# A change to a kernel

A Trainium2 kernel in raw Bass. Each change is traced through the code before it is run; then its result is given, and at the end why.

## The inputs

From the reference program:

~~~python
D_MODEL = 1024
BATCH = 1
SEQ = 128
DEPTH = 2
DEC_BATCH = 1
DEC_SEQ = 512
PAST_LEN = 128
GRID_W = 64
Q_BLOCK = 128
HEAD_DIM = 64
ROPE_BASE = 10000.0
EPS = 1e-6
NEG_INF = -1e30
A_HEADS = 4
A_QK = 32
A_V = 64
B_HEADS = 4
B_KV = 2
WINDOW = 128
C_HEADS = 4
C_KV = 2
D_HEADS = 4
D_Q_LORA = 256
D_KV_LORA = 128
D_NOPE = 64
D_ROPE = 32
D_V = 64
D_QK = D_NOPE + D_ROPE
N_BRANCH = 4
BRANCH_W = 256
PEER_HEADS = 8
PEER_KEYS = 128
PEER_EXPERTS = PEER_KEYS * PEER_KEYS
PEER_QDIM = 256
PEER_HALF = PEER_QDIM // 2
PEER_TOPK = 16
PEER_CHUNK = 128
IN_SIZES = (A_HEADS * 2 * A_QK, A_HEADS * 2 * A_QK, A_HEADS * A_V,
            B_HEADS * HEAD_DIM, B_KV * HEAD_DIM, B_KV * HEAD_DIM,
            C_HEADS * HEAD_DIM, C_KV * HEAD_DIM, C_KV * HEAD_DIM,
            D_Q_LORA, D_KV_LORA, D_ROPE, N_BRANCH * D_MODEL)
IN_COLS = sum(IN_SIZES)
kernel_name = 'hybrid_diffusion_prefix_trunk_step'
~~~

The reference program's inputs, by name, type and shape:

~~~text
x_prompt: float32 [1, 128, 1024]
x_sample: float32 [1, 512, 1024]
c: float32 [1, 1024]
cache_a_k: float32 [1, 2, 128, 4, 2, 32]
cache_a_v: float32 [1, 2, 128, 4, 64]
cache_b_k: float32 [1, 2, 128, 2, 64]
cache_b_v: float32 [1, 2, 128, 2, 64]
cache_c_k: float32 [1, 2, 128, 2, 64]
cache_c_v: float32 [1, 2, 128, 2, 64]
cache_d_ckv: float32 [1, 2, 128, 128]
cache_d_krope: float32 [1, 2, 128, 32]
c_ctx: float32 [1024]
ada_w: float32 [2, 1024, 6144]
ada_b: float32 [2, 6144]
norm1_g: float32 [2, 1024]
norm2_g: float32 [2, 1024]
w_in: float32 [2, 1024, 6304]
a_lam: float32 [2, 4, 32]
a_qk_g: float32 [2, 2, 32]
a_subln_g: float32 [2, 64]
b_sink: float32 [2, 4]
b_qk_g: float32 [2, 2, 64]
c_qk_g: float32 [2, 2, 64]
d_qnorm_g: float32 [2, 256]
d_kvnorm_g: float32 [2, 128]
w_d_qb: float32 [2, 256, 384]
w_d_kvb: float32 [2, 128, 512]
d_qk_g: float32 [2, 2, 96]
w_branch: float32 [2, 4, 256, 1024]
w_out: float32 [2, 1024, 1024]
peer_wq: float32 [2, 1024, 2048]
peer_subkeys: float32 [2, 8, 2, 128, 128]
peer_u: float32 [2, 16384, 1024]
peer_v: float32 [2, 16384, 1024]
~~~

## The kernel

This version passes the check below. Parts that the changes do not touch are left out, as marked.

~~~python
import math
from contextlib import ExitStack
import numpy as np
import concourse.bass as bass
from concourse import mybir
F32 = mybir.dt.float32
F32R = mybir.dt.float32r
U32 = mybir.dt.uint32
ALU = mybir.AluOpType
ACT = mybir.ActivationFunctionType
AX = mybir.AxisListType
P = 128
D = 1024
DC = D // P
DEPTH = 2
LAT, CTX, PAST = 512, 128, 128
TOK = LAT + CTX
# ... lines 18 to 26 left out
SCALE = {"A": A_QK ** -0.5, "B": HD ** -0.5, "C": HD ** -0.5, "D": D_QK ** -0.5}
PH, PK, TOPK = 8, 128, 16
SUB = 2 * PH
E1 = PK
AHEAD, BESIDE = 8, 4
# ... lines 32 to 51 stand in the diff
N_SPLIT = len(SPLIT_NO)
G_ADAB, G_N1, G_N2 = 0, 96, 112
G_AQ, G_AK, G_BQ, G_BK, G_CQ, G_CK = range(128, 134)
G_QA, G_CKV, G_DQ, G_DK, G_SUB = 134, 136, 137, 138, 139
G_LAM, G_SINK, G_LINIT, G_LREST = 140, 268, 272, 273
G_ALL = 274
# ... lines 58 to 62 left out
class Arena:
    def __init__(self, tensor, start, size):
        self.tensor, self.at, self.end = tensor, start, size
    def take(self, *dims):
        n = int(np.prod(dims))
        ap = self.tensor[:, self.at:self.at + n]
        self.at += n
        assert self.at <= self.end, (self.at, self.end)
        if len(dims) == 2:
            ap = ap.rearrange("p (a b) -> p a b", a=dims[0])
        if len(dims) == 3:
            ap = ap.rearrange("p (a b c) -> p a b c", a=dims[0], b=dims[1])
        return ap
# ... lines 76 to 81 left out
def build(nc, xT, csT, consts, trig, vecs, ada, wfm, wv, wdq, wkv, wgate, wout, wq, subk, uT, vtab,
# ... lines 83 to 100 left out
    with ExitStack() as ctx:
        def sb(name, shape, dt=F32):
            return ctx.enter_context(nc.sbuf_tensor(name, shape, dt))
        def sem(name):
            return ctx.enter_context(nc.semaphore(name))
# ... lines 106 to 109 left out
        WR = sb("WR", [P, RING, SLOT])
        CN = sb("CN", [P, C_ALL])
        GN = sb("GN", [P, G_ALL])
        MD = sb("MD", [P, 96])
        CS = sb("CS", [P, 16])
# ... lines 115 to 117 left out
        with nc.sbuf_tensor("AR", [P, AF], F32) as AR:
# ... lines 119 to 123 left out
        PS = ctx.enter_context(nc.psum_tensor("PS", [P, 8, 512], F32))
        PF = PS[:, :, :].rearrange("p a b -> p (a b)")
        def bank(b, n=512, parts=P):
            return PF[0:parts, 512 * b:512 * b + n]
        def halved(base):
            return PF[:, base:base + 1024].rearrange("p (a b) -> p a b", a=2)[:, :, 0:TOK // 2]
# ... lines 130 to 133 left out
        rot96 = CN[0:D_QK, C_RD:C_RD + D_QK]
        ident = CN[:, C_ID:C_ID + P]
        band = {"prev": CN[:, C_PREV:C_PREV + P], "next": CN[:, C_NEXT:C_NEXT + P]}
        iota = CN[:, C_IOTA:C_IOTA + P]
# ... lines 138 to 144 stand in the diff
        MX, NM_, SU, RC, ES = (SM[:, 104 + 8 * i:112 + 8 * i] for i in range(5))
        a = Arena(AR, 0, AF)
        KT = a.take(5, KEYS)
        KR = a.take(KEYS)
        DK = a.take(HEADS, KEYS)
        QT = a.take(6, TOK)
        DQ = a.take(HEADS, TOK)
        QA = a.take(2, TOK)
        VT = a.take(KTILES, 512)
        VD = a.take(KTILES, 256)
        shared = a.at
        q_ = Arena(AR, shared, AF)
        HF = HT[:, :, :].rearrange("p a b -> p (a b)")
        TG = HF[:, 0:6 * LAT].rearrange("p (a b) -> p a b", a=6)
        SQX = HF[:, 6 * LAT:6 * LAT + TOK]
        YB, SQ, YN = q_.take(2, KEYS), q_.take(2, KEYS), q_.take(2, LAT)
        RST = q_.take(KEYS)
        STD = VD.rearrange("p a b -> p (a b)").rearrange("p (a b) -> p a b", a=2)
# ... lines 163 to 168 stand in the diff
        u_ = Arena(AR, shared, AF)
        HSQ, HSTD, HRS = u_.take(2, TOK), u_.take(2, TOK), u_.take(2, TOK)
        g_ = Arena(AR, 0, shared)
        YS, SG, GM = g_.take(DC, TOK), g_.take(2, TOK), g_.take(2, TOK)
        n_ = Arena(AR, 0, AF)
        NSQ, NSTD, NRS = n_.take(DC, TOK), n_.take(TOK), n_.take(TOK)
        p_ = Arena(AR, 0, AF)
        PQ, SK, SS = p_.take(SUB, TOK), p_.take(SUB, PK), p_.take(2, SUB * PK)
        p_ = Arena(AR, 0, AF)
        V1, I1, I1F = p_.take(SUB, TOPK), p_.take(SUB, TOPK), p_.take(SUB, TOPK)
        CV, CI, CM, CE = p_.take(PH, TOPK), p_.take(PH, TOPK), p_.take(PH, TOPK), p_.take(PH, TOPK)
        CA, CB, CAF, CBF = p_.take(PH, TOPK), p_.take(PH, TOPK), p_.take(PH, TOPK), p_.take(PH, TOPK)
        EW = p_.take(3, P)
        EWT = p_.take(3, P)
        CSUM, CRC = p_.take(PH), p_.take(PH)
        HOT = p_.take(2, 8, P)
        GB = p_.take(P, P)
        AS = p_.take(2, TOK)
        S1, S2 = (HF[:, 2048 * i:2048 * (i + 1)] for i in range(2))
        AC = HT
        bar, layer_free = sem("phase_ends"), sem("layer_free")
# ... lines 190 to 196 stand in the diff
        yn_ready, rot_ready, t1_ready, rope_done = sem("normed"), sem("rotated"), sem("cos_part"), sem("rope_done")
        v_out = sem("v_out")
        st_out = sem("states_out")
        s_ready, nm_ready, exp_done, p_ready = sem("scores"), sem("neg_max"), sem("exp_done"), sem("probs")
        t_ready, pt_ready, pv_done, o_done = sem("probs_turned"), sem("probs_t_out"), sem("pv_done"), sem("heads_out")
        sub_sq, sub_ss, sub_std = sem("sub_squares"), sem("sub_sums"), sem("sub_std")
        g_ready, sg_ready, gm_free = sem("gate_ready"), sem("sigmoid_ready"), sem("gated")
        wo_done, q_done = sem("residual_added"), sem("peer_q_out")
        sc_ready, s_evac, cm_ready, ce_ready, tk_ready = (sem(n) for n in (
            "sub_scores", "sub_scores_out", "chosen_minus_max", "chosen_exp", "choice_ready"))
        tr_ready, ewt_ready, hot_ready, gmm_done, g_evac, gd_out = (sem(n) for n in (
            "choice_turned", "choice_t_out", "one_hots", "gates_spread", "gates_copied", "gates_stored"))
        ht_ready, hs_ready, hh_ready, hr_ready = sem("h_scaled"), sem("h_shifted"), sem("h_high"), sem("h_parts")
        hi_ready, split = sem("high_parts"), sem("blocks_split")
        ss_out, ss_in = [sem(f"sub_scores_stored{k}") for k in range(2)], sem("sub_scores_in")
        uh_ready, vh_ready, u_split, v_split = (sem(n) for n in ("u_high", "v_high", "u_split", "v_split"))
        u_in = [sem(f"u_in{k}") for k in range(2)]
        v_in, g_in = [sem(f"v_in{k}") for k in range(2)], [sem(f"g_in{k}") for k in range(2)]
        u_used, ge_done, h_ready, o_ready, ac_done = (sem(n) for n in (
            "u_used", "gelu_done", "gated_gelu", "expert_sums", "expert_sums_added"))
        a_out, a_in = ([sem(f"{n}{k}") for k in range(2)] for n in ("activations_stored", "activations_in"))
        y_out = sem("y_out")
# ... lines 219 to 230 left out
        def phase_end(eng, l, n):
            eng.drain().then_inc(bar, 1)
# ... lines 233 to 236 left out
        def qcols(t):
            return slice(P * t, P * t + P)
        block = ctx.enter_context(nc.Block())
        @block.sync
        def _(sp):
            sp.dma_start(CN[:, :], consts).then_inc(c_in, 16)
            sp.dma_start(CS[:, :], csT).then_inc(c_in, 16)
            sp.dma_start(XT[:, :, :], xT).then_inc(x_in, 16)
            def load(l, n, dst, src):
                sp.wait_ge(w_used, l * BLOCKS + (n + 1))
                sp.dma_start(dst, src).then_inc(w_in[n % RING], 16)
# ... lines 248 to 260 stand in the diff
                sp.dma_start(TG[:, :, :], trig).then_inc(l_in, 16)
                sp.dma_start(KT[:, :, LAT:NEWK], cache_k[l]).then_inc(l_in, 16)
                sp.dma_start(KR[0:D_ROPE, LAT:NEWK], cache_kr[l]).then_inc(l_in, 16)
                sp.dma_start(VT[:, 4, :], cache_v[l]).then_inc(l_in, 16)
                for n in range(RING, N_FM):
                    load(l, B_FM + n, WR[:, (B_FM + n) % RING, 0:D], wfm[l, n])
                for n in range(N_V):
# ... lines 268 to 276 stand in the diff
                        sp.dma_start(WR[:, k, 0:SLOT], wgate[l, i * RING + k]).then_inc(w_in[k], 16)
                for n in range(N_WOUT):
                    load(l, B_WOUT + n, WR[:, (B_WOUT + n) % RING, 0:D], wout[l, n])
                for n in range(N_WQ):
# ... lines 281 to 283 left out
                    load(l, B_WQ + n, WR[:, (B_WQ + n) % RING, 0:D], wq[l, n])
                def load_u(i, step, n):
                    sp.wait_ge(u_split, l * E1 + i * step + (n + 1))
                    sp.dma_start(WR[:, n % 2, 0:D], uT[l, i * step + n]).then_inc(u_in[n % 2], 16)
                def load_v(i, m, tile):
                    sp.wait_ge(v_split, l * E1 + i * 4 + (m + 1))
                    sp.dma_start(WR[:, 2 + m % 2, 0:D], vtab[l, i * 4 + tile]).then_inc(v_in[m % 2], 16)
                def pair(rows, i, k, tile):
                    return rows[bass.ds(i * 4 + (tile + k), 2)].rearrange("a b t -> b a t")
                sp.wait_ge(w_used, l * BLOCKS + (BLOCKS + RING))
# ... lines 294 to 298 left out
                def late(i, first, last):
                    for k in range(4):
# ... lines 301 to 304 left out
                        if k % 2 == 0:
                            sp.wait_ge(o_ready, l * (4 * E1) + i * 16 + (4 * first + 4 * k + 8))
                            sp.dma_start(GT[:, k:k + 2, :], pair(gates, i, k, first + EARLY)).then_inc(g_in[k // 2], 16)
# ... lines 308 to 323 left out
        def _(pe):
            for _ in range(RING):
                pe.nop().then_inc(w_used, 1)
            for _ in range(2):
                pe.nop().then_inc(u_used, 1)
            for _ in range(16):
                pe.nop().then_inc(o_ready, 1)
            for _ in range(2):
                pe.nop().then_inc(gmm_done, 1)
# ... lines 333 to 352 left out
            def weights(l, n):
                pe.wait_ge(w_in[n % RING], l * (16 * PER_SLOT[n % RING]) + 16 * (loads(n) + 1))
                return WR[:, n % RING, :]
            def norm(l, which):
                for c in range(DC):
                    pe.wait_ge(sq_ready, l * (2 * DC) + (which * DC + c + 1))
                    last = both(cols(0), ones, lambda lo, hi: NSQ[:, c, lo:hi], c == 0, c == DC - 1)
                last.then_inc(ss_ready, 1)
            def project(l, n):
# ... lines 362 to 365 left out
                if kind == "dq":
# ... lines 367 to 373 left out
                    last.then_inc(w_used if j == HEADS - 1 else pj_ready, 1)
                elif kind == "dk":
                    w = weights(l, B_KV)
                    both(cols(base, D_QK), w[:, j * D_QK:(j + 1) * D_QK], lambda lo, hi: KT[:, 4, lo:hi], True, False, KEYS)
                    both(cols(base, D_QK), sel_kr, lambda lo, hi: KR[0:D_ROPE, lo:hi], False, True, KEYS).then_inc(pj_ready, 1)
                else:
# ... lines 380 to 385 left out
                    last.then_inc(w_used, 1)
# ... lines 387 to 400 left out
            def rotate(l, n):
# ... lines 402 to 410 left out
                pe.matmul(bank(6, LAT, parts), m, YN[0:parts, r % 2, :], start=True, stop=True).then_inc(rot_ready, 1)
            def values(l):
                pe.wait_ge(y_ready, l * NI + N_FM)
                for n in range(N_V):
# ... lines 415 to 422 left out
                    last.then_inc(w_used, 1)
            def d_values(l):
# ... lines 425 to 429 left out
                last.then_inc(w_used, 1)
            def scores(l, u):
                br, j, t, hh = units[u]
                h = 2 * j + hh
                for g in maps_of[u]:
                    if g >= 2:
                        pe.wait_ge(exp_done, l * NM + (g - 1))
                    if br == "A":
                        f = 2 * h + maps[g][1]
                        rows = slice(32 * (f % 4), 32 * (f % 4) + 32)
                        q, k = QT[rows, f // 4, qcols(t)], KT[rows, f // 4, :]
                    elif br == "D":
                        q, k = DQ[0:D_QK, h, qcols(t)], DK[0:D_QK, h, :]
                    else:
                        rows = slice(64 * (h // 2), 64 * (h // 2) + 64)
                        b = 2 if br == "B" else 4
                        q, k = QT[rows, b + h % 2, qcols(t)], KT[rows, 2 if br == "B" else 3, :]
                    at = 1024 * (g % 2)
                    for lo, hi in key_spans(br, t):
# ... lines 449 to 462 stand in the diff
            def weigh(l, u):
                br, j, t, hh = units[u]
                h = 2 * j + hh
                pe.wait_ge(pt_ready, l * NU + (u + 1))
                if hh == 0 and u >= 4:
                    pe.wait_ge(o_done, l * (NU // 2) + (u // 2 - 1))
                v = {"A": lambda kt: VT[:, kt, 64 * h:64 * h + 64],
                     "B": lambda kt: VT[:, kt, 256 + 64 * (h // 2):320 + 64 * (h // 2)],
                     "C": lambda kt: VT[:, kt, 384 + 64 * (h // 2):448 + 64 * (h // 2)],
                     "D": lambda kt: VD[:, kt, 64 * h:64 * h + 64]}[br]
                tiles = key_tiles(br, t)
                out = PF[64 * hh:64 * hh + 64, 3072 + 512 * (u // 2 % 2):3072 + 512 * (u // 2 % 2) + P]
                for i, kt in enumerate(tiles):
                    last = pe.matmul(out, v(kt), PT[:, u % 2, P * i:P * i + P], start=i == 0, stop=i == len(tiles) - 1)
                last.then_inc(pv_done, 1)
# ... lines 478 to 496 stand in the diff
                        values(l)
                    if s < NI:
                        if items[s] == ("dk", 0):
                            pe.wait_ge(l_in, l * 96 + 80)
# ... lines 501 to 505 left out
                        rotate(l, s - 2)
                d_values(l)
                phase_end(pe, l, 1)
                for s in range(NU + 3):
# ... lines 510 to 516 stand in the diff
                for j in range(2):
                    pe.wait_ge(sub_sq, l * 2 + (j + 1))
                    both(cols(1024 * j), grp64, lambda lo, hi: HSQ[:, j, lo:hi], True, True).then_inc(sub_ss, 1)
                phase_end(pe, l, 3)
                with pe.Fori(0, DC) as i:
                    for k in range(4):
                        pe.wait_ge(w_in[k], l * (16 * PER_SLOT[k]) + i * 16 + 16 * (loads(B_GATE + k) + 1))
                        pe.wait_ge(gm_free, l * N_GATE + i * 4 + (k + 1))
                        pe.wait_ge(split, l * N_SPLIT + i * 4 + (SPLIT_NO[B_GATE] + k + 1))
                        for c in range(DC):
                            last = split_product(half_cols(1024 * (k % 2)), lambda w, c: UR[:, (SPLIT_NO[B_GATE] + k) % 2, w, c * P:(c + 1) * P],
                                                 c, c == 0, c == DC - 1, of_h, EVEN)
                        last.then_inc(g_ready, 1)
                        for e in range(2):
                            last = both(cols(2048 + 1024 * (k % 2)), WR[:, k, D + e * P:D + (e + 1) * P],
                                        lambda lo, hi: OUT[:, 2 * k + e, lo:hi], e == 0, e == 1)
                        last.then_inc(w_used, 1)
                pe.wait_ge(gm_free, l * N_GATE + (N_GATE + 2))
                for n in range(N_WOUT):
                    w = weights(l, B_WOUT + n)
                    if n >= 2:
                        pe.wait_ge(wo_done, l * N_WOUT + (n - 1))
# ... lines 539 to 541 left out
                    last.then_inc(w_used, 1)
# ... lines 543 to 545 left out
                for n in range(N_WQ):
                    part = halves(l, B_WQ + n)
                    if n >= 4:
                        pe.wait_ge(q_done, l * N_WQ + (n - 3))
# ... lines 550 to 553 left out
                    last.then_inc(w_used, 1)
                pe.wait_ge(q_done, l * N_WQ + N_WQ)
# ... lines 556 to 619 left out
        def _(act):
            for _ in range(2):
                act.nop().then_inc(ge_done, 1)
                act.nop().then_inc(g_evac, 1)
            for k in range(2):
                act.nop().then_inc(a_out[k], 16)
            act.wait_ge(c_in, 32)
            nc.scalar.activation(SM[:, 144:160], CS[:, :], ACT.Sigmoid).then_inc(cs_sig, 1)
            act.wait_ge(x_in, 16)
            def norm(l, which):
                for c in range(DC):
                    nc.scalar.activation(NSQ[:, c, :], XT[:, c, :], ACT.Square).then_inc(sq_ready, 1)
                act.wait_ge(ss_ready, l * 2 + (which + 1))
                nc.scalar.activation(NSTD, PF[:, 0:TOK], ACT.Sqrt, bias=eps, scale=1.0 / D).then_inc(std_ready, 1)
            def high_h(l, which):
                for c in range(DC + 1):
                    if c < DC:
                        act.wait_ge(ht_ready, l * (2 * DC) + (which * DC + c + 1))
# ... lines 638 to 641 left out
                    if c >= 1:
                        act.wait_ge(hs_ready, l * (2 * DC) + (which * DC + c))
                        nc.scalar.copy(HR[:, 0, c - 1, :], HT[:, c - 1, :]).then_inc(hh_ready, 1)
            def used(l, n):
                act.wait_ge(w_used, l * BLOCKS + (RING + n + 1))
            def raw(l, n):
# ... lines 648 to 653 left out
                if kind == "kr":
                    nc.scalar.copy(KR[0:D_ROPE, 0:LAT], PF[0:D_ROPE, base:base + LAT])
                    nc.scalar.copy(KR[0:D_ROPE, NEWK:KEYS], PF[0:D_ROPE, base + LAT:base + TOK]).then_inc(y_ready, 1)
# ... lines 657 to 670 left out
                nc.scalar.activation(SQ[0:parts, n % 2, 0:w], PF[0:parts, base:base + w], ACT.Square).then_inc(y_ready, 1)
# ... lines 672 to 682 left out
            def exps(l, u):
                br, j, t, hh = units[u]
                if u >= 3:
                    act.wait_ge(t_ready, l * NU + (u - 2))
                for g in maps_of[u]:
                    s = slice(g % 8, g % 8 + 1)
                    act.wait_ge(nm_ready, l * NM + (g + 1))
                    if br == "B":
                        sink = GN[:, G_SINK + 2 * j + hh:G_SINK + 2 * j + hh + 1]
                        nc.scalar.activation(ES[:, s], sink, ACT.Exp, bias=NM_[:, s], scale=1.0)
                    n = P * len(key_tiles(br, t))
                    nc.scalar.activation(PB[:, u % 3, maps[g][1], 0:n], PF[:, 1024 * (g % 2):1024 * (g % 2) + n], ACT.Exp,
                                         bias=NM_[:, s], scale=SCALE[br], accum_out=SU[:, s]).then_inc(exp_done, 1)
            def turned(l, u):
                br, j, t, hh = units[u]
                act.wait_ge(t_ready, l * NU + (u + 1))
                if u >= 2:
# ... lines 700 to 705 stand in the diff
                nc.scalar.copy(OUT[:, 2 * "ABCD".index(br) + j, qcols(t)], bank(6 + g % 2, P)).then_inc(o_done, 1)
            def sigmoid(l, i, k):
                act.wait_ge(g_ready, l * N_GATE + i * 4 + (k + 1))
                act.wait_ge(gm_free, l * N_GATE + i * 4 + (k + 1))
                nc.scalar.activation(in_halves(SG[:, k % 2, :]), halved(1024 * (k % 2)), ACT.Sigmoid).then_inc(sg_ready, 1)
            def high(l, n):
                m = SPLIT_NO[n]
                act.wait_ge(w_in[n % RING], l * (16 * PER_SLOT[n % RING]) + 16 * (loads(n) + 1))
                before = [x for x in SPLIT_NO if SPLIT_NO[x] == m - 2]
                if before:
                    used(l, before[0])
                nc.scalar.copy(UR[:, m % 2, 0, :], WR[:, n % RING, 0:D]).then_inc(hi_ready, 1)
            with act.Fori(0, DEPTH) as l:
# ... lines 719 to 724 stand in the diff
                high_h(l, 0)
                for s in range(NI + 1):
                    if s < N_FM:
                        high(l, B_FM + s + 2)
                    if s == N_FM:
                        for n in range(2, N_V):
                            high(l, B_V + n)
                        used(l, B_V + N_V - 1)
                        for t in range(TILES):
                            nc.scalar.copy(VT[:, t if t < 4 else 5, :], bank(t if t < 4 else 7)).then_inc(v_out, 1)
# ... lines 735 to 738 left out
                used(l, B_KV)
                act.wait_ge(yn_ready, (l + 1) * NN)
                nc.scalar.copy(VD.rearrange("p a b -> p (a b)"), PF[:, 0:256 * KTILES])
                phase_end(act, l, 1)
                act.dma_start(st_k[l], KT[:, :, NEWK:KEYS]).then_inc(st_out, 16)
                act.dma_start(st_kr[l], KR[0:D_ROPE, NEWK:KEYS]).then_inc(st_out, 16)
                act.dma_start(st_v[l], VT[:, 5, :]).then_inc(st_out, 16)
                for s in range(NU + 4):
                    if s < NU:
                        exps(l, s)
                    if 2 <= s < NU + 2:
                        turned(l, s - 2)
                    if s >= 4 and (s - 4) % 2 == 1:
                        heads(l, (s - 4) // 2)
                def high_gate(i, k):
                    m = SPLIT_NO[B_GATE] + k
                    act.wait_ge(w_in[k % 4], l * (16 * PER_SLOT[k % 4]) + i * 16 + 16 * (loads(B_GATE + k) + 1))
                    if k >= 2:
                        act.wait_ge(g_ready, l * N_GATE + i * 4 + (k - 1))
                    nc.scalar.copy(UR[:, m % 2, 0, :], WR[:, k % 4, 0:D]).then_inc(hi_ready, 1)
# ... lines 759 to 761 left out
                for j in range(2):
                    nc.scalar.activation(HSQ[:, j, :], OUT[:, j, :], ACT.Square).then_inc(sub_sq, 1)
                for j in range(2):
                    act.wait_ge(sub_ss, l * 2 + (j + 1))
                    nc.scalar.activation(HSTD[:, j, :], PF[:, 1024 * j:1024 * j + TOK], ACT.Sqrt, bias=eps,
# ... lines 767 to 784 left out
                for n in range(N_WQ):
# ... lines 786 to 788 left out
                    nc.scalar.copy(in_halves(PQ[:, n, :]), halved(1024 * (n % 4))).then_inc(q_done, 1)
                def high_u(i, step, n):
                    act.wait_ge(u_in[n % 2], l * (8 * E1) + i * (8 * step) + 16 * (n // 2 + 1))
                    act.wait_ge(u_used, l * E1 + i * step + (n + 1))
                    nc.scalar.copy(UR[:, n % 2, 0, :], WR[:, n % 2, 0:D]).then_inc(uh_ready, 1)
# ... lines 794 to 804 left out
                for t in range(TILES):
# ... lines 806 to 808 left out
                    nc.scalar.copy(SS[:, t % 2, :], PF[:, 0:2048]).then_inc(s_evac, 1)
# ... lines 810 to 816 left out
                for t in range(TILES):
# ... lines 818 to 826 left out
                    nc.scalar.copy(EWT.rearrange("p a b -> p (a b)"), PF[:, 2048:2048 + 3 * P]).then_inc(ewt_ready, 1)
# ... lines 828 to 832 left out
                    with act.Fori(0, 2) as i:
                        for m in range(BATCHES):
                            act.wait_ge(gmm_done, l * (32 * TILES) + i * BATCHES + (32 * t + m + 3))
                            nc.scalar.copy(GB[:, :, bass.ds(i * HALF + 4 * m, 4)],
                                           bank(5 + m % 2).rearrange("p (t e) -> p e t", t=4)).then_inc(g_evac, 1)
# ... lines 838 to 840 left out
                    act.dma_start(gates[:, :, qcols(t)].rearrange("a b t -> b a t"), GB[:, :, :]).then_inc(gd_out, 16)
# ... lines 842 to 849 left out
                def high_v(i, m):
# ... lines 851 to 853 left out
                    nc.scalar.copy(VR[:, m % 4, 0, :], WR[:, 2 + m % 2, 0:D]).then_inc(vh_ready, 1)
                def late(i, first, last):
                    for k in range(4):
                        if not last or k < 2:
                            high_u(i, 4, first + EARLY + k + 2)
                        act.wait_ge(h_ready, l * E1 + i * 4 + (first + k + 1))
                        gelu(HW[:, k, :], i, 4, first + EARLY + k)
                        high_v(i, first + k)
                with act.Fori(0, LATE // 4 - 1) as i:
                    late(i, 0, False)
                late(0, LATE - 4, True)
                with act.Fori(0, EARLY // 4) as i:
                    for k in range(4):
                        high_v(i, LATE + k)
# ... lines 868 to 874 stand in the diff
            for _ in range(2):
                dve.nop().then_inc(gm_free, 1)
                dve.nop().then_inc(ac_done, 1)
            dve.wait_ge(c_in, 32)
            dve.wait_ge(cs_sig, 1)
            nc.vector.tensor_tensor(CS[:, :], CS[:, :], SM[:, 144:160], ALU.mult).then_inc(cs_ready, 1)
            dve.wait_ge(x_in, 16)
            def norm(l, which):
                dve.wait_ge(std_ready, l * 2 + (which + 1))
                nc.vector.reciprocal(NRS, NSTD)
                dve.drain()
            def scaled(l, which):
                for c in range(DC):
                    for g, span in enumerate((slice(0, LAT), slice(LAT, TOK))):
                        last = nc.vector.scalar_tensor_tensor(HT[:, c, span], XT[:, c, span], SC[:, which, c, g:g + 1], NRS[:, span],
# ... lines 890 to 896 left out
            def head_norm(l, n):
# ... lines 898 to 901 left out
                gcol = {"aq": G_AQ, "ak": G_AK, "bq": G_BQ, "bk": G_BK, "cq": G_CQ, "ck": G_CK, "qa": G_QA + 1,
# ... lines 903 to 907 left out
                dve.drain()
# ... lines 909 to 914 left out
                dve.drain().then_inc(yn_ready, 1)
            def rope(l, n):
# ... lines 917 to 924 left out
                dve.drain()
                dve.wait_ge(t1_ready, l * NR + (r + 1))
                nc.vector.tensor_tensor(target(kind, j)[:, 0:LAT], T1[0:parts, r % 2, :], T2[0:parts, :], ALU.add).then_inc(rope_done, 1)
                dve.drain()
            def maxima(l, u):
                br, j, t, hh = units[u]
                for g in maps_of[u]:
                    s = slice(g % 8, g % 8 + 1)
                    n = P * len(key_tiles(br, t))
                    at = 1024 * (g % 2)
                    dve.wait_ge(s_ready, l * NM + (g + 1))
                    if br == "B" and t < 4:
# ... lines 937 to 942 left out
                        dve.drain()
                    nc.vector.reduce_max(MX[:, s], PF[:, at:at + n], AX.X)
                    dve.drain()
                    if br == "B":
                        sink = GN[:, G_SINK + 2 * j + hh:G_SINK + 2 * j + hh + 1]
                        nc.vector.tensor_scalar(MX[:, s], MX[:, s], SCALE[br], sink, ALU.mult, ALU.max)
                        dve.drain()
                        nc.vector.tensor_scalar(NM_[:, s], MX[:, s], -1.0, None, ALU.mult).then_inc(nm_ready, 1)
                    else:
                        nc.vector.tensor_scalar(NM_[:, s], MX[:, s], -SCALE[br], None, ALU.mult).then_inc(nm_ready, 1)
            def normalise(l, u):
                br, j, t, hh = units[u]
# ... lines 955 to 958 left out
                if br == "B":
                    nc.vector.tensor_tensor(SU[:, s], SU[:, s], ES[:, s], ALU.add)
                    dve.drain()
                nc.vector.reciprocal(RC[:, s], SU[:, s])
                dve.drain()
# ... lines 964 to 970 left out
                dve.drain()
                nc.vector.scalar_tensor_tensor(p0, p1, r1, p0, ALU.mult, ALU.add).then_inc(p_ready, 1)
            def top16(values, indices, scores, spare, n):
                for b in range(n):
                    nc.vector.max(values(b)[:, 0:8], scores(b))
                dve.drain()
# ... lines 977 to 979 left out
                dve.drain()
                for b in range(n):
                    nc.vector.max(values(b)[:, 8:16], spare(b))
                dve.drain()
                for b in range(n):
                    nc.vector.max_index(indices(b)[:, 8:16], values(b)[:, 8:16], spare(b))
                dve.drain()
            with dve.Fori(0, DEPTH) as l:
                dve.wait_ge(l_in, l * 96 + 16)
                lam = GN[:, G_LAM:G_LAM + 4 * A_QK].rearrange("p (i s k) -> p i s k", i=2, s=2)
                lamp = LAMP.rearrange("p (i k) -> p i k", i=2)
                nc.vector.tensor_tensor(lamp, lam[:, :, 0, :], lam[:, :, 1, :], ALU.mult)
                nc.vector.tensor_tensor(GSUB, GN[:, G_SUB:G_SUB + 1], GN[:, G_LREST:G_LREST + 1], ALU.mult)
                dve.drain()
                nc.vector.reduce_sum(LAMS, lamp, AX.X).then_inc(lam_sum, 1)
                dve.wait_ge(lam_exp, l + 1)
# ... lines 996 to 1011 stand in the diff
                scaled(l, 0)
                dve.wait_ge(l_in, l * 96 + 80)
                for s in range(1, NI + 2):
                    if s <= NI:
                        head_norm(l, s - 1)
                    if s >= 2:
                        rope(l, s - 2)
                phase_end(dve, l, 1)
                for s in range(NU + 1):
                    if s < NU:
                        maxima(l, s)
# ... lines 1023 to 1030 stand in the diff
                    dve.drain()
                    nc.vector.scalar_tensor_tensor(OUT[:, j, :], OUT[:, j, :], GSUB, HRS[:, j, :], ALU.mult, ALU.mult)
                phase_end(dve, l, 3)
                with dve.Fori(0, DC) as i:
                    for k in range(4):
                        dve.wait_ge(sg_ready, l * N_GATE + i * 4 + (k + 1))
                        dve.wait_ge(w_used, l * BLOCKS + i * 4 + (RING + B_GATE + k + 1))
                        br = PF[:, 2048 + 1024 * (k % 2):2048 + 1024 * (k % 2) + TOK]
                        if k == 0:
                            nc.vector.tensor_tensor(YS[:, i, :], SG[:, 0, :], br, ALU.mult).then_inc(gm_free, 1)
                        else:
                            nc.vector.tensor_tensor(GM[:, k % 2, :], SG[:, k % 2, :], br, ALU.mult)
                            dve.drain()
                            nc.vector.tensor_tensor(YS[:, i, :], YS[:, i, :], GM[:, k % 2, :], ALU.add).then_inc(gm_free, 1)
                for n in range(N_WOUT):
                    dve.wait_ge(w_used, l * BLOCKS + (RING + B_WOUT + n + 1))
# ... lines 1047 to 1062 left out
                for t in range(TILES):
# ... lines 1064 to 1069 left out
                    dve.drain()
# ... lines 1071 to 1074 left out
                    dve.drain()
                    nc.vector.tensor_copy(CAF, CAU)
                    nc.vector.tensor_copy(CBF, CBU)
                    dve.drain()
                    for side, place in enumerate((CAF, CBF)):
                        nc.vector.tensor_tensor(m1, place.unsqueeze(3).broadcast_to(all4),
                                                iota16.unsqueeze(1).unsqueeze(1).broadcast_to(all4), ALU.is_equal)
                        dve.drain()
                        nc.vector.tensor_tensor(m2, m1, F4[:, :, side, :].unsqueeze(2).broadcast_to(all4), ALU.mult)
                        dve.drain()
                        nc.vector.reduce_sum(EW[:, side, :].rearrange("p (h k) -> p h k", h=PH), m2, AX.X)
                        dve.drain()
                    dve.wait_ge(ce_ready, l * TILES + (t + 1))
                    nc.vector.reduce_sum(CSUM, CE, AX.X)
                    dve.drain()
                    nc.vector.reciprocal(CRC, CSUM)
                    dve.drain()
                    nc.vector.tensor_tensor(EW[:, 2, :].rearrange("p (h k) -> p h k", h=PH), CE,
                                            CRC.unsqueeze(2).broadcast_to([P, PH, TOPK]), ALU.mult)
                    dve.drain().then_inc(tk_ready, 1)
# ... lines 1095 to 1107 left out
                def gate_and_add(i, m0, activations):
                    for k in range(4):
# ... lines 1110 to 1113 left out
                        dve.drain()
# ... lines 1115 to 1117 left out
                        dve.drain()
                        nc.vector.tensor_tensor(HB[:, k, 1, :], HW[:, k, :], HB[:, k, 0, :].bitcast(F32), ALU.subtract).then_inc(h_ready, 1)
                    for half in range(2):
                        dve.drain()
                        for d in range(DC):
                            dve.wait_ge(o_ready, l * (4 * E1) + i * 16 + (4 * m0 + 16 + 8 * half + d + 1))
                            nc.vector.tensor_tensor(in_halves(AC[:, d, :]), in_halves(AC[:, d, :]), halved(2048 + 1024 * (d % 2)),
                                                    ALU.add).then_inc(ac_done, 1)
                def gelu_done(i, k):
                    dve.wait_ge(ge_done, l * E1 + i * 4 + (EARLY + k + 3))
                def gate_step(i, k, step):
# ... lines 1129 to 1135 left out
                    dve.drain()
# ... lines 1137 to 1140 left out
                def add_sums(i, k, gate_next):
                    dve.drain()
                    for d in range(DC):
                        dve.wait_ge(o_ready, l * (4 * E1) + i * 16 + (4 * LATE + 16 + 4 * k + d + 1))
                        nc.vector.tensor_tensor(in_halves(AC[:, d, :]), in_halves(AC[:, d, :]), halved(2048 + 1024 * (d % 2)),
                                                ALU.add).then_inc(ac_done, 1)
# ... lines 1147 to 1157 left out
                dve.drain()
# ... lines 1159 to 1163 left out
                dve.drain().then_inc(layer_free, 1)
        @block.gpsimd
        def _(pool):
            pool.wait_ge(c_in, 32)
            for _ in range(2):
                pool.nop().then_inc(u_split, 1)
                pool.nop().then_inc(v_split, 1)
            def low(dst, src, high, sem_):
                nc.gpsimd.tensor_tensor(dst, src, high.bitcast(F32), ALU.subtract).then_inc(sem_, 1)
            def low_block(l, n):
                m = SPLIT_NO[n]
                pool.wait_ge(hi_ready, l * N_SPLIT + (m + 1))
                low(UR[:, m % 2, 1, :], WR[:, n % RING, 0:D], UR[:, m % 2, 0, :], split)
            with pool.Fori(0, DEPTH) as l:
                def low_h(which):
# ... lines 1179 to 1184 stand in the diff
                low_h(0)
                def cos_part(n):
                    kind, _ = items[n]
                    r = rope_no[n]
# ... lines 1189 to 1197 left out
                for s in range(NI + 2):
                    if s < N_FM:
# ... lines 1200 to 1288 left out
    row, col = (tok // 64).astype(np.float32), (tok % 64).astype(np.float32)
    for n, (size, start, rows) in enumerate(((A_QK, 0, P), (HD, 0, P), (D_ROPE, D_NOPE, D_QK))):
# ... lines 1291 to 1299 left out
def blocks_of(w):
    k, n = w.shape
    return np.ascontiguousarray(w.reshape(k // P, P, n // P, P).transpose(2, 1, 0, 3)).reshape(n // P, P, k)
def kernel(**inputs):
# ... lines 1304 to 1307 left out
    def chunked(v):
        return v.reshape(DC, P).T
    xall = np.concatenate([x["x_sample"][0], x["x_prompt"][0]])
    xT = xall.T.reshape(DC, P, TOK).transpose(1, 0, 2)
    csT = np.stack([chunked(x["c"][0]), chunked(x["c_ctx"])], axis=2).reshape(P, 16)
    sizes = [256, 256, 256, 256, 128, 128, 256, 128, 128, 256, 128, 32, 4096]
    offs = np.concatenate([[0], np.cumsum(sizes)])
# ... lines 1315 to 1321 stand in the diff
        v = np.concatenate([av, bv, cv], axis=1)
        wv.append(v.reshape(N_V, 2, P, 512).transpose(0, 2, 1, 3).reshape(N_V, P, 1024))
        wdq.append(x["w_d_qb"][l].reshape(2, P, HEADS * D_QK).transpose(1, 0, 2).reshape(P, -1))
        kv = x["w_d_kvb"][l].reshape(P, HEADS, 128)
        wk = np.concatenate([kv[:, :, :64], np.zeros((P, HEADS, D_ROPE), np.float32)], axis=2).reshape(P, -1)
        wkv.append(np.concatenate([wk, kv[:, :, 64:].reshape(P, -1)], axis=1))
        g = blocks_of(gt).reshape(4, DC, P, D)
        b = x["w_branch"][l].reshape(4, 2, P, DC, P).transpose(3, 0, 2, 1, 4).reshape(DC, 4, P, 2 * P)
        wgate.append(np.concatenate([g.transpose(1, 0, 2, 3), b], axis=3).reshape(N_GATE, P, SLOT))
        wout.append(blocks_of(x["w_out"][l]))
        wq.append(blocks_of(x["peer_wq"][l]))
        subk.append(x["peer_subkeys"][l].transpose(3, 0, 1, 2).reshape(P, SUB, PK))
# ... lines 1334 to 1385 left out
~~~

## The check

Each version is built for the chip and then run in the instruction-level simulator with its race detector on. The run must end, and the outputs must be finite and agree with the reference within bounds. A version can fail by a data race, a semaphore race, a deadlock, NaN or inf, wrong values, a read of memory that it has not written, or a refusal by the build. The simulator fills memory that was never written with NaN and refuses most reads of bytes that still belong to an earlier tile.

## Change 1, to the kernel above

~~~diff
--- before.py
+++ after.py
@@ -32,20 +32,18 @@
 PER_TILE = AHEAD + BESIDE
 RING = 4
 SLOT = 1280
-N_ADA1, N_ADA2, N_FM, N_V, N_GATE, N_WOUT, N_WQ = 16, 32, 14, 4, 32, 8, 16
-N_ADA = N_ADA1 + N_ADA2
-B_FM = N_ADA1
+SETS, N_ADA, N_FM, N_V, N_GATE, N_WOUT, N_WQ = 3, 48, 14, 4, 32, 8, 16
+B_FM = N_ADA
 B_V = B_FM + N_FM
 B_DQ = B_V + N_V
 B_KV = B_DQ + 1
-B_ADA2 = B_KV + 1
-B_GATE = B_ADA2 + N_ADA2
+B_GATE = B_KV + 1
 B_WOUT = B_GATE + N_GATE
 B_WQ = B_WOUT + N_WOUT
 BLOCKS = B_WQ + N_WQ
-assert BLOCKS % RING == 0 and B_GATE % RING == 0 and B_ADA2 % RING == 0
+assert BLOCKS % RING == 0 and B_GATE % RING == 0
 def loads(n):
-    pairs = sum(m % RING == n % RING for m in [*range(N_ADA1), *range(B_ADA2, B_GATE)] if m < n)
+    pairs = sum(m % RING == n % RING for m in range(N_ADA) if m < n)
     return n // RING - (pairs if n % 2 else 0)
 PER_SLOT = [loads(BLOCKS + k) for k in range(RING)]
 SPLIT_NO = {n: i for i, n in enumerate([*range(B_FM, B_DQ), *range(B_GATE, B_WOUT), *range(B_WQ, BLOCKS)])}
@@ -138,7 +136,7 @@
         sel_kr = CN[0:D_ROPE, C_SEL:C_SEL + D_QK]
         iota16 = CN[:, C_I16:C_I16 + 16]
         eps = CN[:, C_EPS:C_EPS + 1]
-        MOD2 = PF[:, 2560 + 256:2560 + 256 + 2 * N_ADA2]
+        MODT = PF[:, 1024:1024 + 2 * N_ADA]
         MD4 = MD[:, :].rearrange("p (w c g) -> p w c g", w=6, c=DC)
         SC = SM[:, 0:32].rearrange("p (n c g) -> p n c g", n=2, c=DC)
         LAMP, LAMS, LAME, NLAM, GSUB = SM[:, 32:96], SM[:, 96:98], SM[:, 98:100], SM[:, 100:101], SM[:, 101:102]
@@ -163,6 +161,7 @@
         T1 = HF[:, 6 * LAT + TOK:8 * LAT + TOK].rearrange("p (a b) -> p a b", a=2)
         T2 = RST[:, 0:LAT]
         OUT = HT
+        MODR = Arena(AR, AF - 512 * SETS, AF).take(SETS, 512)
         t_ = Arena(AR, shared, AF)
         PB = t_.take(3, 2, 640)
         PT = t_.take(2, 640)
@@ -190,7 +189,8 @@
         c_in, l_in, x_in = sem("consts_in"), sem("layer_in"), sem("x_in")
         w_in = [sem(f"weights_in{k}") for k in range(RING)]
         w_used = sem("weights_used")
-        cs_ready, mod_copied, lam_sum, lam_exp = sem("cs_ready"), sem("mod_copied"), sem("lam_sum"), sem("lam_exp")
+        cs_ready, lam_sum, lam_exp = sem("cs_ready"), sem("lam_sum"), sem("lam_exp")
+        ada_clear, ada_out, ada_turned = sem("modulation_cleared"), sem("modulation_out"), sem("modulation_turned")
         cs_sig = sem("cs_sig")
         sq_ready, ss_ready, std_ready = sem("norm_squares"), sem("norm_sums"), sem("norm_std")
         pj_ready, y_ready, qs_ready, qstd_ready = sem("proj_ready"), sem("raw_ready"), sem("head_sums"), sem("head_std")
@@ -248,13 +248,11 @@
             with sp.Fori(0, DEPTH) as l:
                 sp.wait_ge(layer_free, l + 1)
                 sp.dma_start(GN[:, :], vecs[l]).then_inc(l_in, 16)
-                def load_ada(i, k, first, at):
-                    sp.wait_ge(w_used, l * BLOCKS + i * RING + (at + k + 2))
-                    sp.dma_start(WR[:, k:k + 2, 0:D], ada[l, bass.ds(i * RING + (first + k), 2)].rearrange("a b t -> b a t")
-                                 ).then_inc(w_in[k], 16)
-                with sp.Fori(0, N_ADA1 // RING) as i:
+                with sp.Fori(0, N_ADA // RING) as i:
                     for k in (0, 2):
-                        load_ada(i, k, 0, 0)
+                        sp.wait_ge(w_used, l * BLOCKS + i * RING + (k + 2))
+                        sp.dma_start(WR[:, k:k + 2, 0:D], ada[l, bass.ds(i * RING + k, 2)].rearrange("a b t -> b a t")
+                                     ).then_inc(w_in[k], 16)
                 for n in range(RING):
                     load(l, B_FM + n, WR[:, (B_FM + n) % RING, 0:D], wfm[l, n])
                 sp.wait_ge(hr_ready, l * (2 * DC) + DC)
@@ -268,9 +266,6 @@
                     load(l, B_V + n, WR[:, (B_V + n) % RING, 0:D], wv[l, n])
                 load(l, B_DQ, WR[:, B_DQ % RING, 0:2 * HEADS * D_QK], wdq[l])
                 load(l, B_KV, WR[:, B_KV % RING, 0:HEADS * (D_QK + HD)], wkv[l])
-                with sp.Fori(0, N_ADA2 // RING) as i:
-                    for k in (0, 2):
-                        load_ada(i, k, N_ADA1, B_ADA2)
                 with sp.Fori(0, N_GATE // RING) as i:
                     for k in range(RING):
                         sp.wait_ge(w_used, l * BLOCKS + i * RING + (B_GATE + k + 1))
@@ -449,14 +444,11 @@
                         last = pe.matmul(PF[:, at:at + hi - lo], q, k[:, lo:hi], start=True, stop=True)
                         at += hi - lo
                     last.then_inc(s_ready, 1)
-            def turn(l, u, modulation):
+            def turn(l, u):
                 br, j, t, hh = units[u]
                 pe.wait_ge(p_ready, l * NU + (u + 1))
                 if u >= 1:
                     pe.wait_ge(pt_ready, l * NU + u)
-                if u % 2 == 0 and 0 <= u // 2 - 1 < N_ADA2:
-                    n = u // 2 - 1
-                    modulation(n // RING, n % RING, B_ADA2, MOD2[:, 2 * RING * (n // RING):2 * RING * (n // RING + 1)])
                 for i in range(len(key_tiles(br, t))):
                     last = pe.transpose(PF[:, 2048 + P * i:2048 + P * i + P], PB[:, u % 3, 0, P * i:P * i + P], ident)
                 last.then_inc(t_ready, 1)
@@ -478,19 +470,28 @@
             pe.wait_ge(c_in, 32)
             pe.wait_ge(cs_ready, 1)
             with pe.Fori(0, DEPTH) as l:
-                def modulation(i, k, at, out):
-                    if k % 2 == 0:
-                        pe.wait_ge(w_in[k], l * (16 * PER_SLOT[k]) + i * 16 + 16 * (at // RING + 1))
-                    if k == 0 and at == 0:
-                        pe.wait_ge(mod_copied, l * (N_ADA1 // RING) + i + 1)
+                def modulation(which, c):
+                    n = 2 * (DC * which + c)
+                    k = n % RING
+                    pe.wait_ge(w_in[k], l * (16 * PER_SLOT[k]) + 16 * (loads(n) + 1))
+                    for j in range(4):
+                        last = pe.matmul(PF[32 * j:32 * j + 2, 2560 + 512 * which:3072 + 512 * which], CS[:, 2 * c:2 * c + 2],
+                                         WR[:, k + j // 2, 512 * (j % 2):512 * (j % 2) + 512], start=c == 0, stop=c == DC - 1)
+                        if j % 2:
+                            last.then_inc(w_used, 1)
+                def turn_modulation(which):
+                    pe.wait_ge(ada_out, l * SETS + which + 1)
+                    out = MODT.rearrange("p (s j q g) -> p s j q g", s=SETS, j=4, q=4)
+                    pick = ident.rearrange("p (j r) -> p j r", j=4)[:, :, 0:2]
+                    for q in range(4):
+                        last = pe.matmul(out[:, which, :, q, :], MODR[:, which, P * q:P * q + P], pick, start=True, stop=True)
+                    last.then_inc(ada_turned, 1)
+                norm(l, 0)
+                for which in range(SETS):
                     for c in range(DC):
-                        last = pe.matmul(out[:, 2 * k:2 * k + 2], WR[:, k, c * P:(c + 1) * P], CS[:, 2 * c:2 * c + 2],
-                                         start=c == 0, stop=c == DC - 1)
-                    last.then_inc(w_used, 1)
-                norm(l, 0)
-                with pe.Fori(0, N_ADA1 // RING) as i:
-                    for k in range(RING):
-                        modulation(i, k, 0, bank(7, 8))
+                        modulation(which, c)
+                for which in range(SETS):
+                    turn_modulation(which)
                 phase_end(pe, l, 0)
                 for s in range(NI + 2):
                     if s == N_FM:
@@ -510,7 +511,7 @@
                     if s < NU:
                         scores(l, s)
                     if 2 <= s < NU + 2:
-                        turn(l, s - 2, modulation)
+                        turn(l, s - 2)
                     if s >= 3:
                         weigh(l, s - 3)
                 phase_end(pe, l, 2)
@@ -700,6 +701,14 @@
                     act.wait_ge(pv_done, l * NU + (u - 1))
                 n = P * len(key_tiles(br, t))
                 nc.scalar.copy(PT[:, u % 2, 0:n], PF[:, 2048:2048 + n]).then_inc(pt_ready, 1)
+            def modulation_rows(l, which):
+                used(l, 2 * DC * (which + 1) - 1)
+                if which == 0:
+                    act.wait_ge(ada_clear, l + 1)
+                for j in range(4):
+                    rows = slice(32 * j, 32 * j + 2)
+                    last = nc.scalar.copy(MODR[rows, which, :], PF[rows, 2560 + 512 * which:3072 + 512 * which])
+                last.then_inc(ada_out, 1)
             def heads(l, g):
                 br, j, t, _ = units[2 * g]
                 act.wait_ge(pv_done, l * NU + (2 * g + 2))
@@ -719,6 +728,8 @@
                 norm(l, 0)
                 act.wait_ge(lam_sum, l + 1)
                 nc.scalar.activation(LAME, LAMS, ACT.Exp).then_inc(lam_exp, 1)
+                for which in range(SETS):
+                    modulation_rows(l, which)
                 high(l, B_FM)
                 high(l, B_FM + 1)
                 phase_end(act, l, 0)
@@ -868,7 +879,6 @@
                 phase_end(act, l, 8)
         @block.vector
         def _(dve):
-            dve.nop().then_inc(mod_copied, 1)
             for _ in range(4):
                 dve.nop().then_inc(h_ready, 1)
             dve.nop().then_inc(layer_free, 1)
@@ -996,16 +1006,14 @@
                 nc.vector.tensor_tensor(NLAM, LAME[:, 1:2], LAME[:, 0:1], ALU.subtract)
                 dve.drain()
                 nc.vector.tensor_tensor(NLAM, NLAM, GN[:, G_LINIT:G_LINIT + 1], ALU.subtract)
-                with dve.Fori(0, N_ADA1 // RING) as i:
-                    dve.wait_ge(w_used, l * BLOCKS + i * RING + 2 * RING)
-                    nc.vector.tensor_copy(MD[:, bass.ds(i * 8, 8)], bank(7, 8)).then_inc(mod_copied, 1)
-                def finish_modulation(lo, hi, which, gcol):
-                    dve.drain()
-                    nc.vector.tensor_tensor(MD[:, lo:hi], MD[:, lo:hi], GN[:, G_ADAB + lo:G_ADAB + hi], ALU.add)
-                    dve.drain()
+                dve.wait_ge(ada_turned, l * SETS + SETS)
+                nc.vector.tensor_copy(MD[:, :], MODT)
+                dve.drain()
+                nc.vector.tensor_tensor(MD[:, :], MD[:, :], GN[:, G_ADAB:G_ADAB + 2 * N_ADA], ALU.add)
+                dve.drain()
+                for which, gcol in enumerate((G_N1, G_N2)):
                     gain = GN[:, gcol:gcol + 16].rearrange("p (c g) -> p c g", c=DC)
                     nc.vector.scalar_tensor_tensor(SC[:, which], MD4[:, 3 * which + 1], 1.0, gain, ALU.add, ALU.mult)
-                finish_modulation(0, 2 * N_ADA1, 0, G_N1)
                 dve.drain()
                 norm(l, 0)
                 phase_end(dve, l, 0)
@@ -1023,8 +1031,6 @@
                     if s >= 1:
                         normalise(l, s - 1)
                 phase_end(dve, l, 2)
-                nc.vector.tensor_copy(MD[:, 2 * N_ADA1:2 * N_ADA], MOD2)
-                finish_modulation(2 * N_ADA1, 2 * N_ADA, 1, G_N2)
                 for j in range(2):
                     dve.wait_ge(sub_std, l * 2 + (j + 1))
                     nc.vector.reciprocal(HRS[:, j, :], HSTD[:, j, :])
@@ -1179,6 +1185,7 @@
                     for c in range(DC):
                         pool.wait_ge(hh_ready, l * (2 * DC) + (which * DC + c + 1))
                         low(HR[:, 1, c, :], HT[:, c, :], HR[:, 0, c, :], hr_ready)
+                nc.gpsimd.memset(MODR, 0.0).then_inc(ada_clear, 1)
                 low_block(l, B_FM)
                 low_block(l, B_FM + 1)
                 phase_end(pool, l, 0)
@@ -1315,7 +1322,7 @@
     swap = np.concatenate([np.arange(64) + 64 * h for h in (0, 2, 1, 3)])
     ada, wfm, wv, wdq, wkv, wgate, wout, wq, vecs, subk = ([] for _ in range(10))
     for l in range(L):
-        ada.append(blocks_of(x["ada_w"][l]))
+        ada.append(x["ada_w"][l].reshape(DC, P, SETS, 2, 1024).transpose(2, 0, 3, 1, 4).reshape(N_ADA, P, 1024))
         aq, ak, av, bq, bk, bv, cq, ck, cv, qa, ckv, kr, gt = (x["w_in"][l][:, offs[i]:offs[i + 1]] for i in range(13))
         kr = np.concatenate([kr, np.zeros((D, P - D_ROPE), np.float32)], axis=1)
         wfm.append(blocks_of(np.concatenate([aq, ak, bq[:, swap], bk, cq[:, swap], ck, qa, ckv, kr], axis=1)))
~~~

### Trace

1. Hunks in order.
 - Constants: SETS=3, N_ADA=48, B_FM=48, B_GATE=68, BLOCKS=124; `loads` counts pairs over range(48).
 - MOD2 (bank 5) goes; MODT = PF columns 1024..1119 (bank 2).
 - MODR: last 1536 columns of AR.
 - Semaphores: `mod_copied` out; `ada_clear`, `ada_out`, `ada_turned` in.
 - SP: one pair loop of 12 trips; the late pair loop is removed.
 - PE: `turn` loses its modulation; `modulation` has CS stationary and WR moving, into banks 5..7; `turn_modulation` writes bank 2.
 - ACT: `modulation_rows`. DVE: one MD copy and both SC sets in phase 0. Pool: a memset of MODR.
 - Host: `ada` layout.

2. Counts. The old sum is 16+14+4+1+1+32+32+8+16 = 124; the new is 48+14+4+1+1+32+8+16 = 124. 124 and 68 divide by 4. `loads(48)` = 12, `loads(49)` = 12−12 = 0, PER_SLOT even = 31, odd = 31−12 = 19. Odd slots receive no increment from pairs (`.then_inc(w_in[k], 16)` with k 0 or 2), so the first odd load is number 1. Consistent.

3. Ring. A pair at n = 4i+k waits for w_used ≥ 124l + n + 2. Four nops precede, so n=0 needs 2, held. n=4 needs 6, i.e. blocks 0 and 1 used, which are its slots. n=46 needs 48: blocks through 43. Each `modulation` call increments at j=1 and j=3, so 24 calls give 48. Block B_FM=48 waits for 49, i.e. block 44. PE's wait for n=0 is w_in[0] ≥ 16, n=2 w_in[2] ≥ 16, n=22 w_in[2] ≥ 96, n=46 w_in[2] ≥ 192. A later pair on a slot is issued only after the earlier one is consumed, so no two DMAs in flight fill one count.

4. Does the increment at j=1 release slot k too soon? The j=0 and j=1 matmuls read WR[:, k], j=2 and j=3 read WR[:, k+1]. The Trainium skill's TensorE page states matmuls complete in program order, so j=1 done implies j=0 done. The pair load waits for both slots anyway.

5. Values. Host: reshape (8,128,3,2,1024), transposed to (set, c, half, P, 1024), so block = 16·set + 2c + half. PE reads half j//2, columns 512·(j%2), so row group j holds output columns 2048·set + 512j onward. K runs over c with start at c=0 and stop at c=7. The output is 2×512, rows g.

6. Column tiles: outputs at partitions 0, 32, 64, 96 of one bank, four groups open at once. Does one group's start clear another's bits? The Trainium skill's PSUM page bounds the clear to a bank × the quadrants written; each j owns a quadrant, and each set owns a bank. Independent. 512 fp32 columns fill one bank exactly. The start partition gives column tile 32j, which is legal; rows start at 0 with K=128. `weigh` already uses output start 64, and 96 is a permitted start.

7. Turning. `pick` is ident columns 32j+g, shape [128,4,2]; MODR slice is [128,128] stationary. out[m,j,g] = MODR[32j+g, which, 128q+m]. Its column in MODT is 32s+8j+2q+g. The modulation column block is 16s+4j+q, and MD wants 2·block+g: the same number. MD4 splits as w, c, g with 16 per w, so 3·which+1 still picks the same vector. The four q matmuls each start and stop in bank 2; a start clears bits, not data, and no q accumulates onto another's columns. Values stand.

8. Are rows of MODR outside 32j..32j+1 defined? The matmul contracts all 128 partitions. `nc.gpsimd.memset(MODR, 0.0).then_inc(ada_clear, 1)` covers all three sets, and ACT waits `ada_clear, l + 1` before its first row write. PE waits `ada_out` ≥ 3l+which+1, which follows ACT's wait and its in-order copies. So zeros and rows both precede the read; NaN fill cannot enter.

9. ACT against PE in PSUM. `used(l, 15)` waits for 124l+20 = 4 nops + 16 blocks, so set 0 in bank 5 is finished; PE meanwhile writes bank 6. Set 2 in bank 7 is read after n=47. PE in `turn_modulation` writes only bank 2, while ACT may read banks 6 and 7. ACT's Sqrt reads columns 0..639, banks 0 and 1, and PE's norm sums precede it through ss_ready. DVE reads bank 2 after `ada_turned` ≥ 3l+3, the last increment of the layer. No shared bank in time.

10. MODR's neighbours in AR. KEYS is 768 (LAT+CTX+PAST), so the printed `take` calls put shared at 19968, and PB and PT end at 25088, so AF ≥ 25088 and MODR starts at or above 23552. In phase 0 NSQ, NSTD and NRS occupy 0..6399. The cache loads after hr_ready go to KT, KR and VT, all below 19968, and TG lies in HT. YN and RST may overlap MODR but are written in phase 1, after `phase_end(pe, l, 0)`, whose drain follows the MODR reads.

11. Layer 1: can the memset hit bytes still in use from layer 0's last phase? ACT's `phase_end(act, l, 8)` and its unguarded NSQ writes directly afterwards show that NSQ's columns of AR are free once that phase ends. Pool's own tail is left out, as is the waiting half of `phase_end` and whatever else shares AR's space. The one `bar` counter is shared by the phases and Pool does take part in phase 0. No printed line shows Pool missing a later end, so this remains a risk, not a finding.

12. PSUM in layer 1: banks 5 and 6 are newly written in phase 0. The last readers are DVE's expert sums at columns 2048..4095. PE's `norm(l, 0)` comes first and waits for sq_ready from ACT, which is past phase 8; the AC sums feed XT, which that Square reads. Bank 2's activations were consumed by ACT before its own end.

13. Removed waits. `turn` drops only the w_in wait and its w_used increments; p_ready and pt_ready stay. Gate loads now come earlier: block 68 waits for 124l+69, i.e. block 64 used, and writes WR only. `high_gate` still waits w_in with loads(68)=17, and UR's earlier blocks were consumed in phase 1. DVE loses the copy after `phase_end(dve, l, 2)`; the last two thirds of MD and SC's second half exist from phase 0, and GN comes under `l_in, l * 96 + 16`.

14. DVE hazards: copy, drain, add, drain, SC writes, drain. MODT is the copy's only PSUM input. The two SC sets are disjoint. Layer 1 rewrites the last two thirds of MD in phase 0, where its first third was already rewritten.

15. Deadlock? PE: norm needs ACT squares, then modulation needs SP, then turn needs ACT. ACT: norm, then lam_sum from DVE (which needs only GN), then rows needing PE and the memset, which Pool issues before its first hi_ready wait. ACT's `high(l, B_FM)` follows the rows and needs SP load 48, which needs block 44 used by PE. DVE waits ada_turned, and std_ready is already given. No cycle.

16. Weighing: the riskiest new access is PE's full-height read of MODR, closed by `act.wait_ge(ada_clear, l + 1)` together with `pe.wait_ge(ada_out, ...)`. Residual doubt lies in the builder's acceptance of a 2-row output at partition 96 and in the unprinted layer boundary for Pool. The forecast is a pass.

Verdict before the run: it passes the check (chance of passing: 82 in 100).

### Result

The version passed the check. It also gave the right result on a Trainium2 chip.

## Why change 1 passed

A near version failed with a data race:

~~~text
PsumBankConflict: PSUM bank conflict (core 0): PE WRITE(PS) and the earlier PE WRITE(PS) both use PSUM bank 6, partitions 0-31, and nothing orders them: the earlier instruction is PE instruction #52 and engine PE is only synchronized with PE instructions through #48. PSUM collision: two Tensor Engine matmuls from different row tiles (stationary operands at SBUF partitions 0 and 32, tiling mode 32x128) write the same PSUM bank quadrant (partitions 0-127 and 0-127) without ordering. The PE array runs different row tiles of one tiling mode concurrently; on trn2 this is NRT error 1004 (PSUM_COLLISION) at 4 or more fp32 columns per matmul and silently wrong sums at 1-2 columns.
[cut]
~~~

From that version to this one (the hunks that bear on the fault; 12 others are left out):

~~~diff
--- before.py
+++ after.py
@@ -139,6 +137,5 @@
         iota16 = CN[:, C_I16:C_I16 + 16]
         eps = CN[:, C_EPS:C_EPS + 1]
-        MOD2 = PF[:, 2560 + 256:2560 + 256 + 2 * N_ADA2]
-        MOD1 = PF[:, 3072:3072 + 2 * N_ADA1]
+        MODT = PF[:, 1024:1024 + 2 * N_ADA]
         MD4 = MD[:, :].rearrange("p (w c g) -> p w c g", w=6, c=DC)
         SC = SM[:, 0:32].rearrange("p (n c g) -> p n c g", n=2, c=DC)
@@ -152,5 +149,4 @@
         DQ = a.take(HEADS, TOK)
         QA = a.take(2, TOK)
-        MODR = QA.rearrange("p a b -> p (a b)")[:, 0:1024].rearrange("p (a b) -> p a b", a=2)
         VT = a.take(KTILES, 512)
         VD = a.take(KTILES, 256)
@@ -166,4 +162,5 @@
         T2 = RST[:, 0:LAT]
         OUT = HT
+        MODR = Arena(AR, AF - 512 * SETS, AF).take(SETS, 512)
         t_ = Arena(AR, shared, AF)
         PB = t_.take(3, 2, 640)
@@ -483,26 +471,26 @@
             pe.wait_ge(cs_ready, 1)
             with pe.Fori(0, DEPTH) as l:
-                def modulation(first, m):
-                    n, c = first + 2 * m, m % DC
+                def modulation(which, c):
+                    n = 2 * (DC * which + c)
                     k = n % RING
                     pe.wait_ge(w_in[k], l * (16 * PER_SLOT[k]) + 16 * (loads(n) + 1))
                     for j in range(4):
-                        last = pe.matmul(PF[32 * j:32 * j + 2, 3584:4096], CS[:, 2 * c:2 * c + 2],
+                        last = pe.matmul(PF[32 * j:32 * j + 2, 2560 + 512 * which:3072 + 512 * which], CS[:, 2 * c:2 * c + 2],
                                          WR[:, k + j // 2, 512 * (j % 2):512 * (j % 2) + 512], start=c == 0, stop=c == DC - 1)
                         if j % 2:
                             last.then_inc(w_used, 1)
-                def turn_modulation(which, out):
-                    pe.wait_ge(ada_out, l * 3 + which + 1)
-                    for j in range(4):
-                        rows = slice(32 * j, 32 * j + 2)
-                        for q in range(4):
-                            b = 4 * j + q
-                            last = pe.matmul(out[:, 2 * b:2 * b + 2], MODR[rows, which // 2, P * q:P * q + P], ident[rows, rows],
-                                             start=True, stop=True)
+                def turn_modulation(which):
+                    pe.wait_ge(ada_out, l * SETS + which + 1)
+                    out = MODT.rearrange("p (s j q g) -> p s j q g", s=SETS, j=4, q=4)
+                    pick = ident.rearrange("p (j r) -> p j r", j=4)[:, :, 0:2]
+                    for q in range(4):
+                        last = pe.matmul(out[:, which, :, q, :], MODR[:, which, P * q:P * q + P], pick, start=True, stop=True)
                     last.then_inc(ada_turned, 1)
                 norm(l, 0)
-                for m in range(DC):
-                    modulation(0, m)
-                turn_modulation(0, MOD1)
+                for which in range(SETS):
+                    for c in range(DC):
+                        modulation(which, c)
+                for which in range(SETS):
+                    turn_modulation(which)
                 phase_end(pe, l, 0)
                 for s in range(NI + 2):
@@ -714,14 +702,16 @@
                 n = P * len(key_tiles(br, t))
                 nc.scalar.copy(PT[:, u % 2, 0:n], PF[:, 2048:2048 + n]).then_inc(pt_ready, 1)
-            def modulation_rows(l, which, n):
-                used(l, n)
+            def modulation_rows(l, which):
+                used(l, 2 * DC * (which + 1) - 1)
+                if which == 0:
+                    act.wait_ge(ada_clear, l + 1)
                 for j in range(4):
                     rows = slice(32 * j, 32 * j + 2)
-                    last = nc.scalar.copy(MODR[rows, which // 2, :], PF[rows, 3584:4096])
+                    last = nc.scalar.copy(MODR[rows, which, :], PF[rows, 2560 + 512 * which:3072 + 512 * which])
                 last.then_inc(ada_out, 1)
             def heads(l, g):
                 br, j, t, _ = units[2 * g]
                 act.wait_ge(pv_done, l * NU + (2 * g + 2))
-                nc.scalar.copy(OUT[:, 2 * "ABCD".index(br) + j, qcols(t)], PF[:, 3072 + P * (g % 2):3072 + P * (g % 2) + P]).then_inc(o_done, 1)
+                nc.scalar.copy(OUT[:, 2 * "ABCD".index(br) + j, qcols(t)], bank(6 + g % 2, P)).then_inc(o_done, 1)
             def sigmoid(l, i, k):
                 act.wait_ge(g_ready, l * N_GATE + i * 4 + (k + 1))
@@ -1200,4 +1186,5 @@
                         pool.wait_ge(hh_ready, l * (2 * DC) + (which * DC + c + 1))
                         low(HR[:, 1, c, :], HT[:, c, :], HR[:, 0, c, :], hr_ready)
+                nc.gpsimd.memset(MODR, 0.0).then_inc(ada_clear, 1)
                 low_block(l, B_FM)
                 low_block(l, B_FM + 1)
~~~

The easiest place to break was `turn_modulation`, where four row pairs at partitions 32j are turned into one bank.

In the near version the stationary operand was `MODR[rows, which // 2, P * q:P * q + P]`, two rows starting at 32j, and for set 0 all four j wrote `MOD1` at column 3072, bank 6. Start partitions 0, 32, 64 and 96 are four different row tiles. The message reports exactly that: bank 6, stationary operands at partitions 0 and 32. Of the two writes it numbers only the earlier, PE instruction #52; the pair is likely the last j=0 product and the first j=1 product.

The rule comes from both the message and the Trainium skill's PSUM page: matmuls of different row tiles of one tiling mode may run together and must not write one bank quadrant unordered. In-order completion on PE does not help there.

This version reads `MODR[:, which, P * q:P * q + P]` with `pick` over all 128 partitions, so each matmul uses full height and no second row tile exists. The price is that the unused rows enter the sum. `nc.gpsimd.memset(MODR, 0.0).then_inc(ada_clear, 1)` and `act.wait_ge(ada_clear, l + 1)` make them zero first.

The trace in hindsight. The forecast was right. Step 8 decided the operand's contents; step 7 noted "MODR slice is [128,128] stationary", the fact that removes the row-tile collision, but no step asked whether two row tiles could meet in one bank: step 6 weighed column tiles and noted of rows only that the products' "rows start at 0 with K=128". Recounted: 48 used blocks from 24 calls, PER_SLOT 31 and 19, MODR at or above 23552.

Step 11 and parts of steps 12 and 13 rested on left-out lines: Pool's tail, the sums reaching XT, bank 2's earlier readers, UR's consumers. The run reports no race at that layer boundary, and it settles the doubt in step 16 about a two-row output at partition 96.

To carry over. When small matmuls or transposes read stationary rows at partitions 32j and write one PSUM bank, check whether they are different row tiles. If they are replaced by one full-height contraction, check that the unused rows are zeroed, or finite where the other operand holds zeros, and ordered, before the read.
